# VectorE softmax normalisation in the attention pipeline: merged into one helper and placed later in each step

A Trainium2 kernel in raw Bass, reviewed for correctness before it was run.

## The reference

~~~python
import jax, jax.numpy as jnp
from jax import lax
import numpy as np
D_MODEL = 1024
BATCH = 1
SEQ = 1024
DEPTH = 2
DEC_BATCH = 1
DEC_SEQ = 64
PAST_LEN = 1024
CHUNK = 64
Q_BLOCK = 128
FOX_HEADS = 8
FOX_HD = 64
FOX_W = FOX_HEADS * FOX_HD
FOX_SCALE = FOX_HD ** -0.5
SWA_HEADS = 8
SWA_KV_HEADS = 2
SWA_GROUP = SWA_HEADS // SWA_KV_HEADS
SWA_HD = 64
SWA_W = SWA_HEADS * SWA_HD
SWA_KV_W = SWA_KV_HEADS * SWA_HD
SWA_SCALE = SWA_HD ** -0.5
SWA_WINDOW = 128
SWA_BACK_CHUNKS = SWA_WINDOW // CHUNK
SWA_KEEP = SWA_WINDOW
MIX_W = FOX_W + SWA_W
IN_SPLITS = (FOX_W, 2 * FOX_W, 3 * FOX_W, 3 * FOX_W + FOX_HEADS, 3 * FOX_W + FOX_HEADS + SWA_W, 3 * FOX_W + FOX_HEADS + SWA_W + SWA_KV_W)
IN_COLS = 3 * FOX_W + FOX_HEADS + SWA_W + 2 * SWA_KV_W
N_MEM = 256
MEM_HEADS = 4
MEM_HD = 128
MEM_W = MEM_HEADS * MEM_HD
MEM_SCALE = MEM_HD ** -0.5
D_FF = 2816
CONV_W = 3
ROPE_THETA = 10000.0
EPS = 1e-6
NEG = -1e30
kernel_name = 'hymba_fox_swa_sink_convglu_stream_step'
def rms_norm(x, g):
    xf = x.astype(jnp.float32)
    y = xf * lax.rsqrt(jnp.mean(xf * xf, axis=-1, keepdims=True) + EPS)
    return (y * g.astype(jnp.float32)).astype(x.dtype)
def rope(x, pos):
    half = x.shape[-1] // 2
    inv_freq = ROPE_THETA ** (-jnp.arange(half, dtype=jnp.float32) / half)
    ang = pos.astype(jnp.float32)[:, None] * inv_freq[None, :]
    cos = jnp.cos(ang)[None, :, None, :]
    sin = jnp.sin(ang)[None, :, None, :]
    xf = x.astype(jnp.float32)
    x1, x2 = xf[..., :half], xf[..., half:]
    return jnp.concatenate([x1 * cos - x2 * sin, x1 * sin + x2 * cos], axis=-1).astype(x.dtype)
def project_heads(h, w_in, b_f):
    B, S, _ = h.shape
    qa, ka, va, fa, qb, kb, vb = jnp.split(h @ w_in, IN_SPLITS, axis=-1)
    logf = jax.nn.log_sigmoid(fa.astype(jnp.float32) + b_f.astype(jnp.float32))
    return (qa.reshape(B, S, FOX_HEADS, FOX_HD), ka.reshape(B, S, FOX_HEADS, FOX_HD),
            va.reshape(B, S, FOX_HEADS, FOX_HD), logf,
            qb.reshape(B, S, SWA_HEADS, SWA_HD), kb.reshape(B, S, SWA_KV_HEADS, SWA_HD),
            vb.reshape(B, S, SWA_KV_HEADS, SWA_HD))
def fox_attend(q, k, v, cq, ck, qpos, kpos):
    s = jnp.einsum('bqhd,bkhd->bhqk', q, k).astype(jnp.float32) * FOX_SCALE
    decay = jnp.swapaxes(cq, 1, 2)[:, :, :, None] - jnp.swapaxes(ck, 1, 2)[:, :, None, :]
    causal = kpos[None, :] <= qpos[:, None]
    p = jax.nn.softmax(jnp.where(causal, s + decay, NEG), axis=-1)
    return jnp.einsum('bhqk,bkhd->bqhd', p.astype(v.dtype), v)
def fox_prompt(q, k, v, logf):
    B, S, H, D = q.shape
    nb = S // Q_BLOCK
    c = jnp.cumsum(logf, axis=1)
    qb = jnp.moveaxis(q.reshape(B, nb, Q_BLOCK, H, D), 1, 0)
    cb = jnp.moveaxis(c.reshape(B, nb, Q_BLOCK, H), 1, 0)
    kpos = jnp.arange(S)
    def block(args):
        i, qi, ci = args
        return fox_attend(qi, k, v, ci, c, i * Q_BLOCK + jnp.arange(Q_BLOCK), kpos)
    o = lax.map(block, (jnp.arange(nb), qb, cb))
    return jnp.moveaxis(o, 0, 1).reshape(B, S, H * D)
def swa_attend(q, k, v, valid, sinks):
    s = jnp.einsum('bnqhgd,bnlhd->bnhgql', q, k).astype(jnp.float32) * SWA_SCALE
    s = jnp.where(valid[None, :, None, None, :, :], s, NEG)
    sink = sinks.astype(jnp.float32).reshape(1, 1, SWA_KV_HEADS, SWA_GROUP, 1, 1)
    m = jnp.maximum(jnp.max(s, axis=-1, keepdims=True), sink)
    e = jnp.exp(s - m)
    p = e / (jnp.sum(e, axis=-1, keepdims=True) + jnp.exp(sink - m))
    return jnp.einsum('bnhgql,bnlhd->bnqhgd', p.astype(v.dtype), v)
def swa_prompt(q, k, v, sinks):
    B, S = q.shape[:2]
    n = S // CHUNK
    qc = q.reshape(B, n, CHUNK, SWA_KV_HEADS, SWA_GROUP, SWA_HD)
    kc = k.reshape(B, n, CHUNK, SWA_KV_HEADS, SWA_HD)
    vc = v.reshape(B, n, CHUNK, SWA_KV_HEADS, SWA_HD)
    pad = jnp.zeros((B, SWA_BACK_CHUNKS, CHUNK, SWA_KV_HEADS, SWA_HD), k.dtype)
    kp = jnp.concatenate([pad, kc], axis=1)
    vp = jnp.concatenate([pad.astype(v.dtype), vc], axis=1)
    kband = jnp.concatenate([kp[:, j:j + n] for j in range(SWA_BACK_CHUNKS + 1)], axis=2)
    vband = jnp.concatenate([vp[:, j:j + n] for j in range(SWA_BACK_CHUNKS + 1)], axis=2)
    L = (SWA_BACK_CHUNKS + 1) * CHUNK
    key_chunk = jnp.arange(n)[:, None] - SWA_BACK_CHUNKS + (jnp.arange(L) // CHUNK)[None, :]
    valid = (key_chunk >= 0)[:, None, :]
    o = swa_attend(qc, kband, vband, valid, sinks)
    return o.reshape(B, S, SWA_W)
def memory_kv(mem, g, w_k, w_v):
    B, M, _ = mem.shape
    m = rms_norm(mem, g)
    return (m @ w_k).reshape(B, M, MEM_HEADS, MEM_HD), (m @ w_v).reshape(B, M, MEM_HEADS, MEM_HD)
def cross_attend(h, w_q, mk, mv, w_o):
    B, S, _ = h.shape
    q = (h @ w_q).reshape(B, S, MEM_HEADS, MEM_HD)
    s = jnp.einsum('bshd,bmhd->bhsm', q, mk).astype(jnp.float32) * MEM_SCALE
    p = jax.nn.softmax(s, axis=-1)
    o = jnp.einsum('bhsm,bmhd->bshd', p.astype(mv.dtype), mv)
    return o.reshape(B, S, MEM_W) @ w_o
def conv_ffn(h, w_up, w_conv, b_conv, w_down, state):
    S = h.shape[1]
    gate, val = jnp.split(h @ w_up, 2, axis=-1)
    gp = jnp.concatenate([state.astype(gate.dtype), gate], axis=1)
    conv = b_conv
    for j in range(CONV_W):
        conv = conv + w_conv[j] * gp[:, j:j + S]
    out = (jax.nn.silu(conv) * val) @ w_down
    return out, gp[:, -(CONV_W - 1):]
def setup_inputs(seed: int = 0) -> dict:
    key = jax.random.key(seed)
    k = jax.random.split(key, 32)
    def nrm(i, shape, scale):
        return scale * jax.random.normal(k[i], shape, jnp.float32)
    return {
        'x_prompt': nrm(0, (BATCH, SEQ, D_MODEL), 1.0),
        'x_sample': nrm(1, (DEC_BATCH, DEC_SEQ, D_MODEL), 1.0),
        'mem_prompt': nrm(2, (BATCH, N_MEM, D_MODEL), 1.0),
        'cache_fox_k': nrm(3, (DEPTH, DEC_BATCH, PAST_LEN, FOX_HEADS, FOX_HD), 1.0),
        'cache_fox_v': nrm(4, (DEPTH, DEC_BATCH, PAST_LEN, FOX_HEADS, FOX_HD), 1.0),
        'cache_fox_logf': jax.nn.log_sigmoid(3.0 + nrm(5, (DEPTH, DEC_BATCH, PAST_LEN, FOX_HEADS), 1.0)),
        'cache_swa_k': nrm(6, (DEPTH, DEC_BATCH, SWA_KEEP, SWA_KV_HEADS, SWA_HD), 1.0),
        'cache_swa_v': nrm(7, (DEPTH, DEC_BATCH, SWA_KEEP, SWA_KV_HEADS, SWA_HD), 1.0),
        'cache_mem_k': nrm(8, (DEPTH, DEC_BATCH, N_MEM, MEM_HEADS, MEM_HD), 1.0),
        'cache_mem_v': nrm(9, (DEPTH, DEC_BATCH, N_MEM, MEM_HEADS, MEM_HD), 1.0),
        'state_conv': nrm(10, (DEPTH, DEC_BATCH, CONV_W - 1, D_FF), 1.0),
        'ln_mix': 1.0 + nrm(11, (DEPTH, D_MODEL), 0.1),
        'w_in': nrm(12, (DEPTH, D_MODEL, IN_COLS), D_MODEL ** -0.5),
        'b_f': jax.random.uniform(k[13], (DEPTH, FOX_HEADS), jnp.float32, 1.0, 5.0),
        'swa_sinks': nrm(14, (DEPTH, SWA_HEADS), 0.5),
        'w_out': nrm(15, (DEPTH, MIX_W, D_MODEL), MIX_W ** -0.5),
        'ln_mem': 1.0 + nrm(16, (DEPTH, D_MODEL), 0.1),
        'ln_memtok': 1.0 + nrm(17, (DEPTH, D_MODEL), 0.1),
        'w_mq': nrm(18, (DEPTH, D_MODEL, MEM_W), D_MODEL ** -0.5),
        'w_mk': nrm(19, (DEPTH, D_MODEL, MEM_W), D_MODEL ** -0.5),
        'w_mv': nrm(20, (DEPTH, D_MODEL, MEM_W), D_MODEL ** -0.5),
        'w_mo': nrm(21, (DEPTH, MEM_W, D_MODEL), MEM_W ** -0.5),
        'ln_ffn': 1.0 + nrm(22, (DEPTH, D_MODEL), 0.1),
        'w_up': nrm(23, (DEPTH, D_MODEL, 2 * D_FF), D_MODEL ** -0.5),
        'w_conv': nrm(24, (DEPTH, CONV_W, D_FF), 0.5),
        'b_conv': nrm(25, (DEPTH, D_FF), 0.02),
        'w_down': nrm(26, (DEPTH, D_FF, D_MODEL), D_FF ** -0.5),
        'ln_final': 1.0 + nrm(27, (D_MODEL,), 0.1),
    }
def reference(x_prompt, x_sample, mem_prompt, cache_fox_k, cache_fox_v, cache_fox_logf,
              cache_swa_k, cache_swa_v, cache_mem_k, cache_mem_v, state_conv,
              ln_mix, w_in, b_f, swa_sinks, w_out, ln_mem, ln_memtok, w_mq, w_mk, w_mv, w_mo,
              ln_ffn, w_up, w_conv, b_conv, w_down, ln_final):
    B, S, _ = x_prompt.shape
    T = x_sample.shape[1]
    P = cache_fox_k.shape[2]
    pos_p = jnp.arange(S)
    pos_s = P + jnp.arange(T)
    xp, xs = x_prompt, x_sample
    fkp, fvp, flp, skp, svp, mkp, mvp, cvp = [], [], [], [], [], [], [], []
    fks, fvs, fls, sks, svs, cvs = [], [], [], [], [], []
    for l in range(DEPTH):
        h = rms_norm(xp, ln_mix[l])
        qa, ka, va, la, qb, kb, vb = project_heads(h, w_in[l], b_f[l])
        qb, kb = rope(qb, pos_p), rope(kb, pos_p)
        o = jnp.concatenate([fox_prompt(qa, ka, va, la), swa_prompt(qb, kb, vb, swa_sinks[l])], axis=-1)
        xp = xp + o @ w_out[l]
        fkp.append(ka); fvp.append(va); flp.append(la)
        skp.append(kb[:, -SWA_KEEP:]); svp.append(vb[:, -SWA_KEEP:])
        mk, mv = memory_kv(mem_prompt, ln_memtok[l], w_mk[l], w_mv[l])
        mkp.append(mk); mvp.append(mv)
        xp = xp + cross_attend(rms_norm(xp, ln_mem[l]), w_mq[l], mk, mv, w_mo[l])
        f, cst = conv_ffn(rms_norm(xp, ln_ffn[l]), w_up[l], w_conv[l], b_conv[l], w_down[l],
                          jnp.zeros((B, CONV_W - 1, D_FF), xp.dtype))
        xp = xp + f
        cvp.append(cst)
        h = rms_norm(xs, ln_mix[l])
        qa, ka, va, la, qb, kb, vb = project_heads(h, w_in[l], b_f[l])
        qb, kb = rope(qb, pos_s), rope(kb, pos_s)
        fk_all = jnp.concatenate([cache_fox_k[l].astype(ka.dtype), ka], axis=1)
        fv_all = jnp.concatenate([cache_fox_v[l].astype(va.dtype), va], axis=1)
        c_all = jnp.cumsum(jnp.concatenate([cache_fox_logf[l].astype(jnp.float32), la], axis=1), axis=1)
        oa = fox_attend(qa, fk_all, fv_all, c_all[:, P:], c_all, pos_s, jnp.arange(P + T))
        sk_all = jnp.concatenate([cache_swa_k[l].astype(kb.dtype), kb], axis=1)
        sv_all = jnp.concatenate([cache_swa_v[l].astype(vb.dtype), vb], axis=1)
        qc = qb.reshape(qb.shape[0], 1, T, SWA_KV_HEADS, SWA_GROUP, SWA_HD)
        valid = jnp.ones((1, 1, SWA_KEEP + T), dtype=bool)
        ob = swa_attend(qc, sk_all[:, None], sv_all[:, None], valid, swa_sinks[l])
        o = jnp.concatenate([oa.reshape(oa.shape[0], T, FOX_W), ob.reshape(ob.shape[0], T, SWA_W)], axis=-1)
        xs = xs + o @ w_out[l]
        fks.append(ka); fvs.append(va); fls.append(la)
        sks.append(sk_all[:, -SWA_KEEP:]); svs.append(sv_all[:, -SWA_KEEP:])
        xs = xs + cross_attend(rms_norm(xs, ln_mem[l]), w_mq[l], cache_mem_k[l].astype(xs.dtype),
                               cache_mem_v[l].astype(xs.dtype), w_mo[l])
        f, cst = conv_ffn(rms_norm(xs, ln_ffn[l]), w_up[l], w_conv[l], b_conv[l], w_down[l], state_conv[l])
        xs = xs + f
        cvs.append(cst)
    y_prompt = rms_norm(xp, ln_final)
    y_sample = rms_norm(xs, ln_final)
    st = lambda a: jnp.stack(a, axis=0)
    return (y_prompt, y_sample,
            st(fkp), st(fvp), st(flp), st(skp), st(svp), st(mkp), st(mvp), st(cvp),
            st(fks), st(fvs), st(fls), st(sks), st(svs), st(cvs))
_drawn_inputs = setup_inputs
def setup_inputs(seed=0):
    import zlib
    import numpy as np
    out = dict(_drawn_inputs(seed))
    spreads = {}
    factors = {'cache_fox_logf': 2.836, 'swa_sinks': 8.0, 'ln_mem': 3.593, 'b_conv': 3.839}
    for name, (base, spread) in spreads.items():
        noise = np.random.default_rng([zlib.crc32(name.encode()), seed]).standard_normal(out[name].shape)
        drawn = base * np.exp(spread * noise) if base else spread * noise
        out[name] = __import__('jax').numpy.asarray(drawn.astype(out[name].dtype))
    for name, factor in factors.items():
        out[name] = (out[name] * factor).astype(out[name].dtype)
    return out
~~~

## The kernel before

This version passed the check below.

Parts that the change does not touch are left out, as marked.

~~~python
from contextlib import ExitStack, contextmanager
import numpy as np
import concourse.bass as bass
from concourse import mybir
F32 = mybir.dt.float32
F32R = mybir.dt.float32r
ACT = mybir.ActivationFunctionType
ALU = mybir.AluOpType
ds = bass.ds
DEPTH, D, SEQ, DEC, PAST = 2, 1024, 1024, 64, 1024
T = SEQ + DEC
KT = D // 128
FOX_H, HD = 8, 64
SWA_H, SWA_KV = 8, 2
PAIRS = FOX_H // 2
MEM, MEM_H = 256, 4
FF = 2816
FT = FF // 128
NB = SEQ // 128
KEEP = 128
EPS = 1e-6
NEG = -1e30
CH = [(0, 384), (384, 768), (768, T)]
HALF = 512
STAT_AT = 2
MEM_TILES = -(-KT * MEM // T)
THIRD, OUTS = 5 * 512, 4 * 512
FOX_SLABS = 10
N_SLABS = 2 + PAIRS * FOX_SLABS + 8 + (4 + PAIRS * 3) + 8 + 16 + MEM_H * 3 + 8 + FT * 6 + 2
assert N_SLABS % 4 == 0
C_MIX, C_MEM, C_TOK, C_FFN = 0, 8, 16, 24
C_CONV = 32
C_BCONV = C_CONV + 3 * FT
C_BF = C_BCONV + FT
C_SINK = C_BF + 1
C_SINK2 = C_SINK + SWA_H
C_STATE = C_SINK2 + PAIRS
N_LC = C_STATE + 2 * FT
N_C8 = SEQ + PAST + DEC
class Place:
    KINDS = ("layer", "slab", "use", "group", "ring", "step", "hi", "self", "store", "norm", "bias", "glu",
             "ntile", "rope", "attn", "third")
    def __init__(self):
        self.n = dict.fromkeys(self.KINDS, 0)
        self.loops = []
    def at(self, kind, more=0, scale=1):
        value = self.n[kind] * scale + more
        for turn, per in self.loops:
# ... lines 49 to 92 left out
def encoder_step(nc, xT, memT, slabs, layer_c, final_c, clogf, swa_tail_k, swa_tail_v,
                 o_y, o_fk, o_fv, o_lf, o_sk, o_sv, o_mk, o_mv, o_cv, o_tk, o_tv):
    ctx = ExitStack()
    with ctx:
        def sem(name):
            return ctx.enter_context(nc.semaphore(name))
# ... lines 99 to 106 left out
        XT = sb("XT", [128, KT, T])
        HH0 = at[0]
        HH, HL = (sb(n, [128, KT, T], F32R) for n in ("HH", "HL"))
        RAW = sb("RAW", [128, 4, HALF])
        WH, WL = (sb(n, [128, 4, HALF], F32R) for n in ("WH", "WL"))
# ... lines 112 to 124 left out
        LC = sb("LC", [128, N_LC])
        FC = sb("FC", [128, KT])
        NSK = sb("NSK", [128, SWA_H + PAIRS])
        RM = sb("RM", [128, MEM])
        CO = sb("CO", [128, FT * 4])
        NM = sb("NM", [128, 3, 2])
        NM1 = sb("NM1", [128, 1])
        SM = sb("SM", [128, 3, 2])
        ES = sb("ES", [128, 3, 2])
        RC = sb("RC", [128, 3, 2])
        QSH, QSL = (sb(n, [128, 128], F32R) for n in ("QSH", "QSL"))
        U0 = at[0]
        QH, QL = (sb(n, [128, T], F32R) for n in ("QH", "QL"))
        KH0, VH0 = at[0], at[0] + 2 * 4 * T
        KH, KL = (sb(n, [128, T], F32R) for n in ("KH", "KL"))
        VH, VL = (sb(n, [128, 9 * 128], F32R) for n in ("VH", "VL"))
        T32 = sb("T32", [128, T])
        XR0 = at[0]
        XR = sb("XR", [128, 3, T])
        PR0 = at[0]
        PR = sb("PR", [128, 3, T])
        PT0 = at[0]
        PTH, PTL = (sb(n, [128, 3, 512], F32R) for n in ("PTH", "PTL"))
        assert at[0] <= nc.sbuf_top, (at[0], nc.sbuf_top)
        ACC = here("ACC", [128, T], F32, XR0 + 4 * KT * MEM)
        SQ = [here(f"SQ{i}", [128, T], F32, U0 + 4 * T * i) for i in range(2)]
        SH, SL = QH, QL
        assert XR0 + 4 * KT * MEM + 4 * T <= PR0
        FZ = here("FZ", [8, T], F32, KH0)
        FA = here("FA", [8, T], F32, KH0 + 4 * T)
        FL = here("FL", [8, T], F32, VH0)
        CLF = here("CLF", [8, PAST], F32, VH0 + 4 * 1152)
        C8 = here("C8", [8, N_C8], F32, PR0)
        MR = here("MR", [128, KT, MEM], F32, XR0)
        MEM_AT = 4 * T * (KT - MEM_TILES)
        MH = here("MH", [128, KT, MEM], F32R, HH0 + MEM_AT)
        ML = here("ML", [128, KT, MEM], F32R, HH0 + 4 * T * KT + MEM_AT)
        PW = here("PW", [128, 3, 512], F32, PR0)
        RX = here("RX", [128, T], F32, PR0 + 4 * 1536)
        MT = here("MT", [128, 2, MEM], F32, PR0 + 4 * 1536)
        QX = here("QX", [128, T], F32, U0 + 4 * T)
        MQH, MQL = (here(n, [128, T], F32R, XR0 + 4 * T * i) for i, n in enumerate(("MQH", "MQL")))
        QUERIES = [(QH, QL), (MQH, MQL)]
        G1H, G1L = (here(n, [128, 2, T], F32R, U0 + i * 8 * T) for i, n in enumerate(("G1H", "G1L")))
        GP = here("GP", [128, 2, T + 4], F32, U0 + 16 * T)
        YY = here("YY", [128, 2, T + 4], F32, U0 + 16 * T + 8 * (T + 4))
        assert U0 + 16 * T + 16 * (T + 4) <= PR0
        YT = here("YT", [128, KT, T], F32, HH0)
        GH, GL = [G0H, G1H], [G0L, G1L]
        PS = ctx.enter_context(nc.psum_tensor("PS", [128, 8 * 512], F32))
        decays = nc.dram_tensor("decays", [8, N_C8], F32).ap()
# ... lines 176 to 178 left out
        cos_t = nc.inline_tensor(np.tile(np.cos(angle), (4, 1)).astype(np.float32), name="cos_t").ap()
# ... lines 180 to 229 left out
        FOX_SCALE = float(HD) ** -0.5
        MEM_SCALE = float(128) ** -0.5
# ... lines 232 to 236 left out
        def fox_steps():
# ... lines 238 to 258 left out
            tiles = [(j * 128, 128) for j in range(PAST // 128)]
            steps.insert(0, dict(kind="fox_s", width=PAST + DEC, heads=1,
                              pieces=[("set", 0, 0, PAST, XR[:, 2, 0:PAST], big, None),
                                      ("group", 0, PAST, DEC, XR[:, 2, PAST:T], NM1, None)],
                              groups=[tiles[0:4], tiles[4:8], [(PAST, DEC)]],
                              outs=[(64 * h, 64, 64 * h, 64 * h, SEQ, DEC) for h in range(2)], scale=FOX_SCALE))
            return steps
        def swa_steps(pair):
            steps = []
            kv = 64 * (pair // 2)
            for i in range(NB):
                n = 128 if i == 0 else 256
                steps.append(dict(kind="swa", i=i, pair=pair, width=512, heads=2,
                                  pieces=[("set", 512 * h, 256 * h, n, band[:, 256 - n:256],
                                           NSK[:, 2 * pair + h:2 * pair + h + 1], 2 * pair + h) for h in range(2)],
                                  groups=[[(256 * h + 128 * j, 128) for j in range(n // 128) for h in range(2)]],
                                  plan=both(n // 128, max(0, i - 1)),
                                  outs=[(kv, 64, 128 * h, 64 * h, i * 128, 128) for h in range(2)], scale=FOX_SCALE))
            steps.insert(0, dict(kind="swa_s", pair=pair, width=KEEP + DEC, heads=1,
                              pieces=[("set", 0, 0, KEEP + DEC, zero[:, 0:KEEP + DEC],
                                       NSK[:, SWA_H + pair:SWA_H + pair + 1], SWA_H + pair)],
                              groups=[[(0, 128), (128, DEC)]],
                              outs=[(kv, 64, 64 * h, 64 * h, SEQ, DEC) for h in range(2)], scale=FOX_SCALE))
            return steps
        def mem_steps(head):
            steps = [dict(kind="mem", i=i, head=head, width=2 * MEM, heads=2,
                          pieces=[("set", 512 * h, MEM * h, MEM, zero[:, 0:MEM], big, None) for h in range(2)],
                          groups=[[(MEM * h + 128 * j, 128) for j in range(MEM // 128) for h in range(2)]],
                          plan=both(MEM // 128, head * 2),
                          outs=[(0, 128, 0, 0, i * 256, 256)], scale=MEM_SCALE) for i in range(NB // 2)]
            steps.insert(0, dict(kind="mem_s", head=head, width=MEM, heads=1,
                              pieces=[("set", 0, 0, MEM, zero[:, 0:MEM], big, None)],
                              groups=[[(0, 128), (128, 128)]],
                              outs=[(0, 128, 0, 0, SEQ, DEC)], scale=MEM_SCALE))
            return steps
        V_GROUPS = [[0, 1, 2], [3, 4], [5, 6], [7, 8]]
        def group_areas(tiles):
            whole = [j for j, (_, rows) in enumerate(tiles) if rows == 128]
            areas = [(128, 0, 128 * len(whole))] if whole else []
            return areas + [(rows, 128 * j, 128) for j, (_, rows) in enumerate(tiles) if rows < 128]
        @block.sync
# ... lines 300 to 320 left out
        def _(pool):
# ... lines 322 to 325 left out
            def split(turn, s):
                pool.wait_ge(raw_in[s], turn * 16 + 16)
                if not isinstance(turn, int):
                    pool.wait_ge(w_used, turn * 4 + (s - 3))
                pool.tensor_tensor(WH[:, s, :], RAW[:, s, :], zero[:, 0:1].to_broadcast([128, HALF]), ALU.add).then_inc(w_hi, 1)
# ... lines 331 to 339 left out
        def _(pe0):
# ... lines 341 to 346 left out
            owed = []
            state = {"last": None, "bare": False}
            def mm(pe, *a, **k):
                ins = pe.matmul(*a, **k)
                state["last"], state["bare"] = ins, not owed
                if owed:
                    ins.then_inc(owed.pop(0), 1)
            def signal(s, now=False):
                if state["bare"]:
                    state["last"].then_inc(s, 1)
                    state["bare"] = False
                else:
                    assert not now
                    owed.append(s)
            def claim(pe):
# ... lines 362 to 364 left out
            def at(s, c):
                return THIRD if c == 2 else s * 1024 + c * 512
            def products(pe, s, steps, chunks, first, last):
                for cs in ([c for c in (range(2), range(2, 3)) if c[0] < len(chunks)] if first else [range(3)]):
                    if first and cs[0] == 2:
                        pe.wait_ge(third_free, place.at("third", 1))
                        place.add("third")
                    for i, terms in enumerate(steps):
                        for k, (w, x) in enumerate(terms):
                            for c in cs:
                                if c < len(chunks):
                                    a, b = chunks[c]
                                    o = at(s, c)
                                    mm(pe, PS[:, o:o + b - a], w, x[:, a:b], start=(first and i == 0 and k == 0),
                                       stop=(last and i == len(steps) - 1 and k == len(terms) - 1))
            def done(s):
                signal(full[s], now=True)
# ... lines 382 to 387 left out
            def project(pe, xh, xl, chunks, fresh=None):
                s = claim(pe)
                for half in range(2):
                    slot = slab(pe)
                    for ks in ((0, 1), (2,), (3,)):
                        steps = []
                        for k in ks:
                            kt = half * 4 + k
                            if fresh is not None and k == ks[-1]:
                                pe.wait_ge(h_ready, place.at("ntile", fresh + kt + 1))
                            steps.append([(w[:, slot, k * 128:(k + 1) * 128], x[:, kt, :])
# ... lines 399 to 421 left out
            def stat(pe, width):
                s = claim(pe)
                pe.wait_ge(stat_ready, place.at("norm", 1))
                products(pe, s, [[(mean_r[:], SH[:]), (mean_r[:], SL[:])]], CH if width == T else [(0, width)], True, True)
                done(s)
                place.add("norm")
            def value_tiles(pe, tiles_of, rows_of, back):
                place.add("use", -back)
# ... lines 430 to 440 left out
            def value_hook(pe, back):
                value_tiles(pe, V_GROUPS, own_values, back)
                held_groups[:] = [place.at("group", 2)] * len(held_groups)
            def scores(pe, st, held):
                s = claim(pe)
                o = s * 1024
                def product(out, width, lh, ll, rh, rl, mask=None):
                    for a, b, last in ((lh, rh, False), (lh, rl, False), (ll, rh, True)):
                        for c in range(0, width, 512):
                            e = min(width, c + 512)
                            mm(pe, PS[:, out + c:out + e], a, b[:, c:e], start=(a is lh and b is rh),
                               stop=last and not (mask is not None and e == width))
                    if mask is not None:
                        n = mask.shape[1]
                        mm(pe, PS[:, out + width - n:out + width], ident_r[:], mask[:], start=False, stop=True)
# ... lines 456 to 508 left out
            def values(pe, st, s, ring, held):
                o = OUTS
                pe.wait_ge(o_free, place.at("step", s + 1))
                tile = 0
                n_tiles = sum(len(g) for g in st["groups"])
                for gi, tiles in enumerate(st["groups"]):
                    pe.wait_ge(g_free, held_groups[ring + gi])
                    slot = (ring + gi) % 3
                    held_slot = None
                    if st["kind"] == "fox_s" and gi < 2:
                        held_slot = slab(pe)
                    for j, (col, rows) in enumerate(tiles):
                        out, n, q0, first, last = o, 128, 0, tile == 0, tile == n_tiles - 1
                        if "plan" in st:
                            if st["plan"][tile] is None:
                                tile += 1
                                continue
                            kt, n, c, first, last = st["plan"][tile]
                            out = o + c
                            v = [x[:, kt * 128:(kt + 1) * 128] for x in (VH, VL)]
                        elif st["kind"] == "fox_s" and rows < 128:
                            v = [x[0:rows, tile * 128:(tile + 1) * 128] for x in (VH, VL)]
                        elif st["kind"] == "fox_s":
# ... lines 532 to 542 left out
                        for a, b, k in ((0, 0, 0), (0, 1, 1), (1, 0, 2)):
                            mm(pe, PS[:, out:out + n], v[a], p[b], start=(first and k == 0), stop=(last and k == 2))
                        tile += 1
                    if gi == len(st["groups"]) - 1:
                        signal(o_full, now=True)
                    signal(pt_used)
                    if held_slot is not None:
                        signal(w_used)
                if st["kind"] in ("swa_s", "mem_s"):
                    signal(w_used)
            def attention(pe, steps, hooks, ready=None):
# ... lines 554 to 560 left out
                for st in steps:
                    rings.append(rings[-1] + len(st["groups"]))
                held = {}
                for s in range(-1, len(steps) + 3):
                    if 2 <= s < len(steps) + 2:
                        transposes(pe, steps[s - 2], s - 2)
                    if s >= 3:
                        values(pe, steps[s - 3], s - 3, rings[s - 3], held)
                    if s in hooks:
                        hooks[s]()
                    if s + 1 < len(steps):
                        scores(pe, steps[s + 1], held)
                place.add("step", len(steps))
                place.add("ring", rings[-1])
            def own_values(tile):
# ... lines 576 to 578 left out
            def layer(pe, l):
# ... lines 580 to 582 left out
                def fox(pe, turn):
# ... lines 584 to 586 left out
                    one()
                    n = len(fox_steps())
                    attention(pe, fox_steps(), {1: one, 2: lambda: value_hook(pe, 2), n - 1: one, n: one})
                    attention(pe, fox_steps(), {1: one, 2: lambda: value_hook(pe, 2)})
# ... lines 591 to 651 left out
        def step_areas(st):
            if st["heads"] == 1:
                return [(0, st["width"])]
            return [(p, p + n) for _, _, p, n, _, _, _ in st["pieces"]]
        @block.scalar
        def _(act0):
# ... lines 658 to 662 left out
            def wait_own(act, ins):
                ins.then_inc(act_self, 1)
                place.add("self")
                act.wait_ge(act_self, place.at("self"))
            def hi(act, pieces):
                for out, in_ in pieces:
                    ins = copy(act, out, in_)
                ins.then_inc(hi_done, 1)
# ... lines 671 to 692 left out
            def squares(act, m, ready):
                ready()
                if m >= 3:
                    act.wait_ge(sq_used, place.at("norm", m - 2, 7))
                return ACC if m == 0 else SQ[m % 2]
            def split_sums(act, width):
                act.wait_ge(sq_used, place.at("norm", 7, 7))
                hi(act, [(SH[:, 0:width], ACC[:, 0:width])])
            def inverse_rms(act, out, width):
# ... lines 702 to 709 left out
                wait_read(act, place)
                act.activation(out[:, 0:width], out[:, 0:width], ACT.Exp, scale=-0.5).then_inc(rms_ready, 1)
                place.add("use")
                place.add("norm")
            def tile_hi(act, dst, tmp, kt):
                act.wait_ge(ht_ready, place.at("ntile", kt + 1))
# ... lines 716 to 720 left out
            def attention(act, steps, r, hooks, each=None):
                n = len(steps)
                for s in range(n + 3):
                    if 2 <= s < n + 2:
# ... lines 725 to 730 left out
                    if s < n:
# ... lines 732 to 737 left out
                        for h, (a, b) in enumerate(step_areas(st)):
                            sink = st["pieces"][h][6]
                            if sink is not None:
                                act.activation(ES[:, s % 3, h:h + 1], NSK[:, sink:sink + 1], ACT.Exp,
                                               bias=NM[:, s % 3, h:h + 1], scale=-1.0)
                            p = probs(st, s % 3, a, b)
                            ins = act.activation(p, p, ACT.Exp,
                                                 bias=NM[:, s % 3, h:h + 1], scale=-1.0, accum_out=SM[:, s % 3, h:h + 1])
                        ins.then_inc(e_ready, 1)
                    if s >= 3:
                        act.wait_ge(o_full, place.at("step", s - 2))
                        hi(act, [(G0H[g:g + rows, r, t:t + m], PS[p:p + rows, OUTS + c:OUTS + c + m])
                                 for p, rows, c, g, t, m in steps[s - 3]["outs"]])
                    if each and 2 <= s < 2 + KT:
                        each(s - 2)
                    if s in hooks:
# ... lines 754 to 765 left out
            def rope_fill(act, base):
                if base is T32:
                    act.wait_ge(t32_out, place.at("store", 16, 16))
                wait_full(act, place)
# ... lines 770 to 788 left out
            def layer(act, l):
# ... lines 790 to 800 left out
                wait_own(act, act.activation(FA[:], FZ[:], ACT.Abs))
                wait_own(act, act.activation(FA[:], FA[:], ACT.Exp, scale=-1.0))
                act.activation(FA[:], FA[:], ACT.Ln, bias=one[0:8, :]).then_inc(ln_done, 1)
                act.wait_ge(lf_ready, place.at("layer", 1))
# ... lines 805 to 807 left out
                def fox(act, turn):
# ... lines 809 to 841 left out
                    biases(turn * 2)
                    n = len(fox_steps())
                    attention(act, fox_steps(), 0, {1: lambda: value_tile(turn * 2), 2: value_hook,
                                                    n - 1: next_keys, n: queries})
# ... lines 846 to 879 left out
                for pair in range(PAIRS):
                    last = pair == PAIRS - 1
                    hooks = {} if last else {3: lambda: rope_fill(act, T32), 4: lambda: rope_swap(act, T32, (0, 1)),
                                             5: lambda: rope_swap(act, T32, (2, 3)), NB: lambda: query_parts(pair + 1)}
                    if pair == 0:
                        hooks[2] = lambda: value_groups(act, V_GROUPS, lambda t: 128 if t < NB else DEC)
                    attention(act, swa_steps(pair), pair % 2, hooks,
                              each=(lambda kt: tile_hi(act, MH, lambda kt: MT[:, kt % 2, :], kt)) if last else None)
                    if last:
                        place.add("ntile", KT)
                    if pair % 2:
                        down(act, last)
                def norm_tile(kt):
                    tile_hi(act, HH, lambda kt: PR[:, 1 + kt % 2, :], kt)
# ... lines 894 to 965 left out
        def _(dve0):
# ... lines 967 to 977 left out
            dve0.tensor_scalar(mean_r[:], ident[:], 0.0, 1.0 / D, ALU.mult, ALU.add).then_inc(const_ok, 1)
            dve0.memset(QSH[:].bitcast(F32), 0.0).then_inc(dve_self, 1)
            dve0.memset(QSL[:].bitcast(F32), 0.0).then_inc(const_ok, 1)
            dve0.wait_ge(memset_ok, 4)
            place.add("self")
            def wait_own(dve, ins):
                ins.then_inc(dve_self, 1)
                place.add("self")
                dve.wait_ge(dve_self, place.at("self"))
            def lo(dve, pieces):
                dve.wait_ge(hi_done, place.at("hi", 1))
                place.add("hi")
                for out, in_, high in pieces:
                    ins = dve.tensor_tensor(out, in_, high.bitcast(F32), ALU.subtract)
                return ins
# ... lines 993 to 999 left out
            def group_lo(dve, areas, low, high):
                b = (6 + place.n["group"] % 2) * 512
                lo(dve, [(low[0:rows, c:c + n], PS[0:rows, b + c:b + c + n], high[0:rows, c:c + n]) for rows, c, n in areas])\
                    .then_inc(g_free, 1)
                place.add("group")
            def value_groups(dve, groups, rows_of, first=0):
                for tiles in groups:
                    areas = group_areas([(0, rows_of(t)) for t in tiles])
                    c = (first + tiles[0]) * 128
                    group_lo(dve, areas, VL[:, c:], VH[:, c:])
            def sample_queries(dve):
                wait_all_read(dve, place)
                for out, src in ((QSH, QH), (QSL, QL)):
                    for h in range(2):
                        r = slice(64 * h, 64 * h + 64)
                        ins = dve.tensor_copy(out[r, r], src[r, SEQ:T].bitcast(F32))
                ins.then_inc(attn_ready, 1)
                place.add("attn")
            def add_square(dve, m, width=T):
                dve.wait_ge(sq_ready, place.at("norm", m + 1, 8))
                if m > 1:
                    dve.wait_ge(sq_used, place.at("norm", m - 1, 7))
                dve.tensor_tensor(ACC[:, 0:width], ACC[:, 0:width], SQ[m % 2][:, 0:width], ALU.add).then_inc(sq_used, 1)
            def split_sums(dve, width):
                lo(dve, [(SL[:, 0:width], ACC[:, 0:width], SH[:, 0:width])]).then_inc(stat_ready, 1)
            def await_rms(dve):
                place.add("use")
                place.add("norm")
                dve.wait_ge(rms_ready, place.at("norm"))
            def tile_scaled(dve, src, gains, scale, tmp, kt):
                if kt >= 2:
                    dve.wait_ge(h_ready, place.at("ntile", kt - 1))
                dve.scalar_tensor_tensor(tmp(kt), src(kt), gains[:, kt:kt + 1], scale, ALU.mult, ALU.mult)\
                    .then_inc(ht_ready, 1)
            def tile_lo(dve, tmp, high, low, kt):
                lo(dve, [(low[:, kt, :], tmp(kt), high[:, kt, :])]).then_inc(h_ready, 1)
            def normalised(dve, src, gains, scale, tmp, high, low):
                for kt in range(KT):
                    tile_scaled(dve, src, gains, scale, tmp, kt)
                    if kt >= 1:
                        tile_lo(dve, tmp, high, low, kt - 1)
                tile_lo(dve, tmp, high, low, KT - 1)
                place.add("ntile", KT)
            def attention(dve, steps, r, hooks, each=None, each_lo=None):
                n = len(steps)
                def own(ins):
                    ins.then_inc(dve_self, 1)
                    place.add("self")
                def add_sinks(j):
                    dve.wait_ge(e_ready, place.at("step", j + 1))
                    if steps[j]["pieces"][0][6] is not None:
                        h, k = steps[j]["heads"], j % 3
                        own(dve.tensor_tensor(SM[:, k, 0:h], SM[:, k, 0:h], ES[:, k, 0:h], ALU.add))
                def invert_sums(j):
                    h, k = steps[j]["heads"], j % 3
                    if steps[j]["pieces"][0][6] is not None:
                        dve.wait_ge(dve_self, place.at("self"))
                    own(dve.reciprocal(RC[:, k, 0:h], SM[:, k, 0:h]))
                def scale(j):
                    st, k = steps[j], j % 3
                    dve.wait_ge(dve_self, place.at("self"))
                    for i, (a, b) in enumerate(step_areas(st)):
                        p = probs(st, k, a, b)
                        ins = dve.tensor_scalar(p, p, RC[:, k, i:i + 1], None, ALU.mult)
                    ins.then_inc(p_ready, 1)
                for s in range(n + 3):
                    last = s - 1 if 1 <= s < n + 1 else None
                    if last is not None:
                        add_sinks(last)
                        between = s < n and len(steps[s]["pieces"]) > 1 and steps[last]["pieces"][0][6] is not None
                        if not between:
                            invert_sums(last)
                    if s < n:
                        st = steps[s]
                        o = place.bank_set() * 1024
                        waits = [(full[place.bank_set()], place.set_count(1))]
                        if s == 0 and st["kind"] == "fox_s":
                            place.add("bias")
                            waits.append((bias_in, place.at("bias", 0, 64)))
                        if s >= 3:
                            waits.append((p_used, place.at("step", s + 1)))
                        wait_apart(dve, memset_ok, 4, waits)
                        heads = 0
                        for j, (where, c, p, m, bias, start, _) in enumerate(st["pieces"]):
                            if where == "set":
                                src, sig = PS[:, o + c:o + c + m], free[place.bank_set()]
                            else:
                                g = (6 + place.n["group"] % 2) * 512
                                wait_apart(dve, memset_ok, 4, [(g_full, place.at("group", 1)),
                                                               (free[place.bank_set()], place.set_count(2))])
                                src, sig = PS[:, g:g + m], g_free
                                place.add("group")
                            half_max = st["kind"] == "fox_s" and j == 0
                            acc = NM1[:] if half_max else NM[:, s % 3, heads:heads + 1]
                            ins = dve.tensor_tensor_reduce(probs(st, s % 3, p, p + m), src, bias, -st["scale"], start[:],
                                                           ALU.add, ALU.min, acc)
                            heads += not half_max
                            if j == 0 and last is not None and between:
                                invert_sums(last)
                            if half_max or j == len(st["pieces"]) - 1:
                                ins.then_inc(sig, 1)
                        place.add("use")
                    if last is not None:
                        scale(last)
                    if each and 3 <= s < 3 + KT:
                        each_lo(s - 3)
                    if 2 <= s < n + 2:
                        for tiles in steps[s - 2]["groups"]:
                            slot = ring[0] % 3
                            group_lo(dve, group_areas(tiles), PTL[:, slot, :], PTH[:, slot, :])
                            ring[0] += 1
                    if s >= 3:
                        lo(dve, [(G0L[g:g + rows, r, t:t + m], PS[p:p + rows, OUTS + c:OUTS + c + m], G0H[g:g + rows, r, t:t + m])
                                 for p, rows, c, g, t, m in steps[s - 3]["outs"]]).then_inc(o_free, 1)
                    if each and 2 <= s < 2 + KT:
                        each(s - 2)
                    if s in hooks:
                        hooks[s]()
                place.add("step", n)
                ring[0] = 0
            ring = [0]
            def down(dve, with_squares):
                wait_all_read(dve, place)
                for m in range(KT):
                    wait_full(dve, place)
                    over_tile(place, lambda src, a, b: dve.tensor_tensor(like(XT[:, m, :], a, b), src,
                                                                         like(XT[:, m, :], a, b), ALU.add), last_reader=True)
                    place.add("use")
                    if with_squares and m >= 2:
                        add_square(dve, m - 1)
                if with_squares:
                    add_square(dve, KT - 1)
                    split_sums(dve, T)
            def rope_product(dve, out, table):
                dve.wait_ge(trig_in, place.at("layer", 32, 32))
                dve.wait_ge(swap_in, place.at("rope", 64, 64))
                dve.tensor_tensor(out[:], out[:], XR[:, table, :], ALU.mult).then_inc(dve_self, 1)
                place.add("self")
            def rope_sum(dve, out, base):
                dve.wait_ge(dve_self, place.at("self"))
                dve.tensor_tensor(out, RX[:], base[:], ALU.add).then_inc(roped, 1)
                place.add("rope")
            def rotate(dve, out, base):
                place.add("use")
                rope_product(dve, base, 0)
                rope_product(dve, RX, 1)
                rope_sum(dve, out, base)
            for m in range(1, KT):
                add_square(dve0, m, MEM)
            split_sums(dve0, MEM)
            await_rms(dve0)
            for m in range(1, KT):
                add_square(dve0, m)
            split_sums(dve0, T)
            def layer(dve, l):
                await_rms(dve)
                dve.wait_ge(lc_in, place.at("layer", 32, 32))
# ... lines 1157 to 1170 left out
                def fox(dve, turn):
# ... lines 1172 to 1181 left out
                    queries()
                    n = len(fox_steps())
                    attention(dve, fox_steps(), 0, {1: skip_values, 2: value_hook, n - 1: keys, n: queries})
                    attention(dve, fox_steps(), 1, {1: skip_values, 2: value_hook})
# ... lines 1186 to 1208 left out
                for pair in range(PAIRS):
                    last = pair == PAIRS - 1
                    hooks = {} if last else rope_hooks() | {NB: lambda: query_parts(pair + 1)}
                    if pair == 0:
                        hooks[2] = lambda: value_groups(dve, V_GROUPS, lambda t: 128 if t < NB else DEC)
                    attention(dve, swa_steps(pair), pair % 2, hooks,
                              each=token_tile if last else None,
                              each_lo=lambda kt: tile_lo(dve, lambda kt: MT[:, kt % 2, :], MH, ML, kt))
                    if last:
                        place.add("ntile", KT)
                    if pair % 2:
                        down(dve, last)
                def norm_scaled(kt):
                    tile_scaled(dve, lambda kt: XT[:, kt, :], LC[:, C_MEM:C_MEM + KT], PR[:, 0, :],
# ... lines 1223 to 1299 left out
def _layer_slabs(x, l):
# ... lines 1301 to 1304 left out
    out = [_in_blocks(np.tile(w_in[:, f0:s0], (1, 16)))]
# ... lines 1306 to 1357 left out
def _layer_constants(x, l):
# ... lines 1359 to 1363 left out
    c.append(np.tile(x["b_f"][l], 16)[:, None])
# ... lines 1365 to 1369 left out
_OUTS = [("y", (128, KT, T)), ("fk", (DEPTH * PAIRS, 128, T)), ("fv", (DEPTH * PAIRS, 128, T)),
# ... lines 1371 to 1373 left out
def kernel(**inputs):
# ... lines 1375 to 1393 left out
    for name, a in data.items():
        a = np.ascontiguousarray(a)
        arrays[f"in_{name}"] = a
        args.append(nc.dram_tensor(f"in_{name}", a.shape, _mybir.dt.from_np(a.dtype), kind="ExternalInput").ap())
    for name, shape in _OUTS:
        args.append(nc.dram_tensor(f"out_{name}", shape, _mybir.dt.float32, kind="ExternalOutput").ap())
    encoder_step(nc, *args)
    r = _run(nc, [arrays], core_ids=[0]).results[0]
    got = {name: r[f"out_{name}"] for name, _ in _OUTS}
    def heads(a, n, hd, tokens):
        a = a.reshape(DEPTH, n * hd, -1).transpose(0, 2, 1)[:, tokens]
        return a.reshape(DEPTH, 1, a.shape[1], n, hd)
# ... lines 1406 to 1408 left out
    cv = got["cv"].reshape(DEPTH, 128, FT, 2, 2).transpose(3, 0, 4, 2, 1).reshape(2, DEPTH, 1, 2, FF)
    def window(tail, own):
        a = np.concatenate([tail, own.transpose(0, 2, 1)[:, KEEP:]], 1)
        return a.reshape(DEPTH, 1, KEEP, SWA_KV, HD)
    return (y[None, prompt], y[None, sample],
            heads(got["fk"], FOX_H, HD, prompt), heads(got["fv"], FOX_H, HD, prompt), lf[:, None, prompt],
            heads(got["sk"], SWA_KV, HD, slice(0, KEEP)), heads(got["sv"], SWA_KV, HD, slice(0, KEEP)),
            heads(got["mk"], MEM_H, 128, slice(0, MEM)), heads(got["mv"], MEM_H, 128, slice(0, MEM)), cv[0],
            heads(got["fk"], FOX_H, HD, sample), heads(got["fv"], FOX_H, HD, sample), lf[:, None, sample],
            window(got["tk"], got["sk"]), window(got["tv"], got["sv"]), cv[1])
~~~

## The change

The VectorE side of `attention` normalises each step's probabilities by adding the sink term, inverting the row sum and scaling the tile. The change gathers the three pieces `add_sinks`, `invert_sums` and `scale` into one helper `norm(j)`, with each dependent operation guarded by `wait_own`. It runs `norm(s - 1)` after step `s`'s score reduction and after the low parts of step `s - 2`'s transposed groups. Waiting for ScalarE's exponentials thus comes after VectorE work that is already due.

~~~diff
--- before.py
+++ after.py
@@ -1041,35 +1041,20 @@
                 tile_lo(dve, tmp, high, low, KT - 1)
                 place.add("ntile", KT)
             def attention(dve, steps, r, hooks, each=None, each_lo=None):
                 n = len(steps)
-                def own(ins):
-                    ins.then_inc(dve_self, 1)
-                    place.add("self")
-                def add_sinks(j):
+                def norm(j):
+                    st, k = steps[j], j % 3
                     dve.wait_ge(e_ready, place.at("step", j + 1))
-                    if steps[j]["pieces"][0][6] is not None:
-                        h, k = steps[j]["heads"], j % 3
-                        own(dve.tensor_tensor(SM[:, k, 0:h], SM[:, k, 0:h], ES[:, k, 0:h], ALU.add))
-                def invert_sums(j):
-                    h, k = steps[j]["heads"], j % 3
-                    if steps[j]["pieces"][0][6] is not None:
-                        dve.wait_ge(dve_self, place.at("self"))
-                    own(dve.reciprocal(RC[:, k, 0:h], SM[:, k, 0:h]))
-                def scale(j):
-                    st, k = steps[j], j % 3
-                    dve.wait_ge(dve_self, place.at("self"))
+                    h = st["heads"]
+                    if st["pieces"][0][6] is not None:
+                        wait_own(dve, dve.tensor_tensor(SM[:, k, 0:h], SM[:, k, 0:h], ES[:, k, 0:h], ALU.add))
+                    wait_own(dve, dve.reciprocal(RC[:, k, 0:h], SM[:, k, 0:h]))
                     for i, (a, b) in enumerate(step_areas(st)):
                         p = probs(st, k, a, b)
                         ins = dve.tensor_scalar(p, p, RC[:, k, i:i + 1], None, ALU.mult)
                     ins.then_inc(p_ready, 1)
                 for s in range(n + 3):
-                    last = s - 1 if 1 <= s < n + 1 else None
-                    if last is not None:
-                        add_sinks(last)
-                        between = s < n and len(steps[s]["pieces"]) > 1 and steps[last]["pieces"][0][6] is not None
-                        if not between:
-                            invert_sums(last)
                     if s < n:
                         st = steps[s]
                         o = place.bank_set() * 1024
                         waits = [(full[place.bank_set()], place.set_count(1))]
@@ -1093,22 +1078,20 @@
                             acc = NM1[:] if half_max else NM[:, s % 3, heads:heads + 1]
                             ins = dve.tensor_tensor_reduce(probs(st, s % 3, p, p + m), src, bias, -st["scale"], start[:],
                                                            ALU.add, ALU.min, acc)
                             heads += not half_max
-                            if j == 0 and last is not None and between:
-                                invert_sums(last)
                             if half_max or j == len(st["pieces"]) - 1:
                                 ins.then_inc(sig, 1)
                         place.add("use")
-                    if last is not None:
-                        scale(last)
                     if each and 3 <= s < 3 + KT:
                         each_lo(s - 3)
                     if 2 <= s < n + 2:
                         for tiles in steps[s - 2]["groups"]:
                             slot = ring[0] % 3
                             group_lo(dve, group_areas(tiles), PTL[:, slot, :], PTH[:, slot, :])
                             ring[0] += 1
+                    if 1 <= s < n + 1:
+                        norm(s - 1)
                     if s >= 3:
                         lo(dve, [(G0L[g:g + rows, r, t:t + m], PS[p:p + rows, OUTS + c:OUTS + c + m], G0H[g:g + rows, r, t:t + m])
                                  for p, rows, c, g, t, m in steps[s - 3]["outs"]]).then_inc(o_free, 1)
                     if each and 2 <= s < 2 + KT:
~~~

## The check

The check is the build for the chip, then a run in the instruction-level simulator with its race detector on. The run must end, and the outputs must be finite and agree with the reference within bounds. The ways it can end:

A. it passes
B. a data race: two accesses to the same memory (SBUF, PSUM or DRAM) that nothing orders, a PSUM bank conflict among them
C. a semaphore race: a wait that different increments can meet, or an increment or clear that is not ordered with a wait and can change what the wait sees
D. deadlock or hang: instructions wait on each other for ever, whether the build finds the cycle, the simulator stops, or the run times out
E. NaN or inf turns up in an output or on the way
F. wrong values: finite, but they differ from the reference by more than the check allows
G. a read of memory that was never written or still holds another tile's data, or an access out of bounds
H. the build refuses the kernel: no space, an operand or instruction that the hardware rules do not allow, or a check of the builder such as low-precision accumulation
I. the chip stops the program with an error

## The review, before the run

Each step now runs on VectorE as reduce(s), `each_lo(s - 3)`, the `group_lo` calls of step s-2, `norm(s - 1)`, output low parts of s-3, `each`, hooks. Before, the `e_ready` wait stood ahead of reduce(s) and the scaling ahead of `group_lo`.

**Deadlock through the new order (least trusted place).** `p_ready` for s-1 now comes after `group_lo` of s-2.
- That `group_lo` needs ScalarE's high copy, which needs PE's transposes of s-2. These need `p_ready` of s-2, given by `norm(s - 2)` one trip earlier.
- PE uses `p_ready` of s-1 only in its trip s+1, at `transposes(pe, steps[s - 2], s - 2)`. Nothing visible in PE trip s or ScalarE's start of trip s needs it.
- `norm(s - 1)` waits for `e_ready` at step s, produced by ScalarE in trip s-1. ScalarE needed reduce(s-1), also a trip earlier.

**Signals left owed on PE.** `signal(pt_used)` after a step's last group may ride on a later matmul. Near the end, with no hook or scores left, that could be a transpose of s-1, which waits for `p_ready`.
- A cycle would need the high copy of s-2 to want the last group of s-3. With three PT slots, group R+gi needs R+gi-3 released, so this needs gi = 2.
- Of the step lists shown, only `fox_s` has three groups, and it is step 0. A width of at most T gives a fox prompt block two groups; swa and mem have one.
- For gi = 1, group R-2 is either a non-final group of s-3, signalled on a bare matmul, or the last of s-4, already flushed by then. No cycle.

**High/low pairing.** `lo` counts `hi_done` in order. `norm` contains no `lo`, so the sequence of each_lo, groups, outs and hooks is unchanged and still matches ScalarE's.

**Self semaphore.** Old code incremented `dve_self` twice with a sink and once without; `norm` does the same through `wait_own`. Each wait asks for the total so far, and only VectorE increments it. Rope products between hooks add to the same total, in order.

**Same-engine read after write.** The sink add is waited for before the reciprocal, and the reciprocal before `tensor_scalar` reads `RC`. The Trainium skill's VectorE page asks for a semaphore here because the pipeline drain alone does not protect a per-partition scalar. `NM1` keeps its own wait on `free`.

**Buffers used again without the earlier `e_ready` wait.**
- `NM[:, s % 3]` was last read by ScalarE in step s-3; `norm(s - 3)` waited for that in trip s-2, before reduce(s).
- `SM` and `ES` slot k: ScalarE rewrites them after reduce(s), which follows `norm(s - 3)` on VectorE.
- The probability slot is guarded for s >= 3 by `waits.append((p_used, place.at("step", s + 1)))`. PE's transposes of s-3 run in its trip s-1, so the wait can be met.
- For s < 3, the previous attention's final `group_lo` calls have already waited for ScalarE copies of all its transposes. Norm tiles in PR were covered by `tile_lo`, and C8 by `bias_in`.

**PSUM.** Reduce, group and output reads keep their own `full`, `hi_done`, `free`, `g_free` and `o_free` signals. Banks and signalling instructions are the same.

**Names and edges.** `st` and `k` are local to `norm`; `last` and `between` have no remaining use. `1 <= s < n + 1` calls `norm` for 0 through n-1 once each, so `p_ready` is raised n times. At s = n the reduce is skipped, and `norm(n - 1)` precedes PE's last transposes in trip n+1.

**Numerics.** Same operations, operands and rounding. Each slot's `SM` is final before inversion.

The residual risk lies in the omitted bodies of `transposes` and the hooks, which would have to depend on an earlier `p_ready`.

A 92%, B 2%, C 1%, D 3%, E 0.5%, F 0.5%, G 0.3%, H 0.5%, I 0.2%.

Forecast: A

## The result

The version passed the check.

## Why

The change moves one block of VectorE work. In trip s, the wait on `e_ready`, the sum inversion and the scaling of step s-1 now follow reduce(s), `each_lo` and the `group_lo` calls of step s-2. Two questions decide it: does anything ahead of the block need what the block gives, and did anything now ahead of it lean on the old early wait?

**Order of group_lo and norm.** In VectorE code order, `group_lo` for `steps[s - 2]` stands before `norm(s - 1)` in the same trip.
- `group_lo` waits on `hi_done`, which ScalarE raises after PE's `transposes(pe, steps[s - 2], s - 2)`.
- Those transposes need `p_ready` of s-2, which `norm(s - 2)` gave in trip s-1. The `p_ready` that `norm(s - 1)` raises is first used in PE trip s+1.
- On ScalarE the order is exponentials of s-1 in trip s-1, then the group copies of s-2 in trip s, whose lines are left out under `if 2 <= s < n + 2`. For s from 2 to n, a finished `group_lo` then implies that `e_ready` for s-1 has been raised.

Calling `norm(s - 2)` at this place would deadlock: `group_lo` of s-2 would stand ahead of the only instruction that lets its transposes start.

**Owed PE signals.** `signal(pt_used)` after a step's last group can ride on the next matmul, near the end a transpose of s-1 if that transpose issues through `mm`. That transpose now lies behind `group_lo` of s-2. The loop closes only if step s-2 has a third group, since with three PT slots only gi = 2 waits for the last group of s-3. `fox_s` has three, but `steps.insert(0, ...)` makes it step 0. A prompt block sees at most SEQ = 1024 keys, two groups of four 128-column tiles. This is inferred; the prompt entries of `fox_steps` are left out.

**Reuse of NM, SM, ES and the probability slots.** Reduce(s) no longer stands behind the wait on `e_ready` of s-1.
- It writes slot s % 3, last read by ScalarE for step s-3, and `norm(s - 3)` waited for that in trip s-2.
- ScalarE rewrites `SM` and `ES` only for step s, whose exponentials work on what reduce(s) wrote; reduce(s) follows `norm(s - 3)`.
- The probability slot has `waits.append((p_used, place.at("step", s + 1)))`, unchanged. For the first three steps, the previous call's last `group_lo` already implies that all its transposes were done.

With two slots instead of three, reduce(s) would overwrite the `NM` slot that ScalarE read for s-2, and the `e_ready` wait for that read, in `norm(s - 2)`, would stand one trip earlier; the margin would be a single trip.

**Same-engine dependencies.** The sink add and the reciprocal each go through `wait_own`, so `RC` is complete before `tensor_scalar` reads it as a per-partition scalar. Dropping the second `wait_own` would leave that read unordered.

**Counts.** `if 1 <= s < n + 1` calls `norm` n times, and `place.add("step", n)` comes after the loop, so every `place.at("step", j + 1)` uses the right base. A guard of `1 <= s < n` would omit `norm(n - 1)` and leave PE's last transposes waiting.

**Numbers.** The operands and operations are the same as before, so rounding is unchanged.

The pass does not settle whether the new order is faster. The bodies of `transposes`, `probs` and ScalarE's group copies are left out, so their part rests on the passing run. The broken variants above were not run.

## On a chip

No run on a chip is shown. The page "VectorE: DVE Perf Modes" of the Trainium skill says that VectorE's drain does not protect a per-partition scalar read, and the code covers this with `wait_own`. Actual engine timing, and whether the later scaling helps or delays PE, remain open.

## The review in hindsight

The forecast was right. The deciding step was to follow `p_ready` of s-1 to its first use, "PE uses `p_ready` of s-1 only in its trip s+1", and to show that `group_lo` of s-2 depends on the `p_ready` given one trip earlier. Tracing the owed `pt_used` signal was the second useful step: the move adds a real edge there, from `p_ready` of s-1 back to `group_lo` of s-2.

One sentence in that trace is wrong: "A width of at most T gives a fox prompt block two groups." T is 1088, and at 512 columns per slot that would make three groups, exactly the case the argument had to exclude. The right bound is SEQ = 1024, because prompt queries see only prompt keys. The conclusion stands with that bound.

The review also took the `p_used` wait as satisfiable without accounting for its `s + 1`. The code shown does not give the starting count. The wait keeps its place and value from the version that passed. The signals that VectorE raises for other engines ahead of reduce(s) are the same in both orders: `p_ready` of s-2 precedes it and `p_ready` of s-1 follows it. So the move does not change whether this wait can be met.

## What to carry to other kernels

When a block moves later within a software-pipelined trip, list what now runs ahead of it and check that none of that needs, through other engines, the signal the block raises. Include signals deferred to a later instruction, since they can add an edge that the plain wait list does not show. Then check which buffer reuse the moved wait used to protect, counting slots against how many trips earlier the remaining wait stands. Keep an explicit wait between a VectorE statistic and its use as a per-partition scalar; the VectorE page of the Trainium skill reports stale reads without one.
